# A change to a kernel

A Trainium2 kernel in Tile. Each change is traced through the code before it is run; then its result is given, and at the end why.

## The inputs

From the reference program:

~~~python
D_MODEL = 2048
BATCH = 1
SEQ = 1024
DEPTH = 1
D_MIX = D_MODEL
CONV_K = 4
S5_WIDTH = D_MIX // 4
S5_GROUP = 16
S5_NGROUPS = S5_WIDTH // S5_GROUP
S5_STATE = 64
S5_DT_MIN = 1e-3
S5_DT_MAX = 1e-1
ML_HEADS = 4
ML_DV = 192
ML_DQK = ML_DV // 2
ML_WIDTH = ML_HEADS * ML_DV
ML_QK_DIM = ML_HEADS * ML_DQK
ML_CHUNK = 64
SSD_WIDTH = D_MIX - S5_WIDTH - ML_WIDTH
SSD_HEADDIM = 64
SSD_HEADS = SSD_WIDTH // SSD_HEADDIM
SSD_GROUPS = 4
SSD_RATIO = SSD_HEADS // SSD_GROUPS
SSD_STATE = 128
SSD_CHUNK = 128
SSD_CONV_DIM = SSD_WIDTH + 2 * SSD_GROUPS * SSD_STATE
SSD_DT_MIN = 1e-3
SSD_DT_MAX = 1e-1
IN_SIZES = (S5_WIDTH, S5_WIDTH,
            2 * ML_QK_DIM, ML_WIDTH,
            ML_HEADS, ML_HEADS, ML_WIDTH,
            ML_WIDTH,
            SSD_CONV_DIM, SSD_HEADS, SSD_WIDTH)
N_IN = sum(IN_SIZES)
DEEPNORM_ALPHA = (2.0 * DEPTH) ** 0.25
DEEPNORM_BETA = (8.0 * DEPTH) ** -0.25
EPS = 1e-5
kernel_name = 'hybrid_s5_mlstm_ssd_parallel_heads'
~~~

The reference program's inputs, by name, type and shape:

~~~text
x: float32 [1, 1024, 2048]
w_in: float32 [1, 2048, 6676]
w_out: float32 [1, 2048, 2048]
ln_g: float32 [1, 2048]
ln_b: float32 [1, 2048]
s5_lambda_re: float32 [1, 32, 64]
s5_lambda_im: float32 [1, 32, 64]
s5_log_step: float32 [1, 32]
s5_b_re: float32 [1, 32, 64, 16]
s5_b_im: float32 [1, 32, 64, 16]
s5_c_re: float32 [1, 32, 16, 64]
s5_c_im: float32 [1, 32, 16, 64]
s5_d: float32 [1, 512]
s5_w_glu: float32 [1, 512, 512]
s5_b_glu: float32 [1, 512]
ml_conv_w: float32 [1, 4, 768]
ml_conv_b: float32 [1, 768]
ml_i_bias: float32 [1, 4]
ml_f_bias: float32 [1, 4]
ml_norm_g: float32 [1, 768]
ssd_conv_w: float32 [1, 4, 1792]
ssd_conv_b: float32 [1, 1792]
ssd_dt_bias: float32 [1, 12]
ssd_a_log: float32 [1, 12]
ssd_d: float32 [1, 12]
ssd_norm_g: float32 [1, 768]
~~~

## The kernel

This version passes the check below. Parts that the changes do not touch are left out, as marked.

~~~python
from contextlib import ExitStack, nullcontext
import concourse.bass as bass
import concourse.tile as tile
from concourse import mybir
from concourse.masks import make_identity
from concourse._compat import with_exitstack
F32 = mybir.dt.float32
F32R = mybir.dt.float32r
BF16 = mybir.dt.bfloat16
I32 = mybir.dt.int32
AF = mybir.ActivationFunctionType
ALU = mybir.AluOpType
PSUM = bass.MemoryType.PSUM
DRAM = bass.MemoryType.DRAM
P = 128
L = 1024
D = 2048
HT = 512
NK = 16
EPS = 1e-5
ALPHA = 2.0 ** 0.25
QSC = 96.0 ** -0.5
NEG = -1.0e30
NWARM = 8
NGB, NRB, NZ = 22, 7, 21
NGH, NRH = 27, 3
_W = dict(ssd_conv_w=56, ssd_conv_b=14, ml_conv_w=24, ml_conv_b=6, ssd_d=6, ssd_norm_g=6, ml_norm_g=6, s5_b_glu=4, s5_lre=32, s5_lim=32, s5_lst=32)
_COLS, NCOL = {}, 0
# ... lines 29 to 32 left out
def hybrid_trunk(ctx: ExitStack, tc: tile.TileContext, a: dict, out: bass.AP, dbg=None):
    nc = tc.nc
    pe, act, dve, pool, sync = nc.tensor, nc.scalar, nc.vector, nc.gpsimd, nc.sync
    cp = ctx.enter_context(tc.tile_pool(name="cp", bufs=1))
    xp = ctx.enter_context(tc.tile_pool(name="xp", bufs=8))
    wp = ctx.enter_context(tc.tile_pool(name="wp", bufs=3))
    pj = ctx.enter_context(tc.tile_pool(name="pj", bufs=4, space=PSUM))
    mx = ctx.enter_context(tc.tile_pool(name="mx", bufs=4, space=PSUM))
    dr = ctx.enter_context(tc.tile_pool(name="dr", bufs=1, space=DRAM))
    if dbg is not None:
        mixT = dbg
    else:
        mixT = dr.tile([D, L], F32, name="mixT", tag="mixT")
    def gt(name, shape=(P, HT), dtype=F32):
        return gp.tile(list(shape), dtype, name=name, tag="g")
    def pm(name):
        return mx.tile([P, HT], F32, name=name, tag="mx")
    ident = cp.tile([P, P], F32, name="ident")
    make_identity(nc, ident)
    tri = cp.tile([P, P], F32, name="tri")
    pool.memset(tri, 1.0)
    pool.affine_select(out=tri, in_=tri, pattern=[[1, P]], compare_op=ALU.is_ge, fill=0.0, base=0, channel_multiplier=-1)
    low = cp.tile([P, P], F32, name="low")
    pool.memset(low, 0.0)
    pool.affine_select(out=low, in_=low, pattern=[[1, P]], compare_op=ALU.is_ge, fill=NEG, base=0, channel_multiplier=-1)
    def causal(t):
        pool.affine_select(out=t, in_=t, pattern=[[0, 4], [1, P]], compare_op=ALU.is_ge, fill=0.0, base=0, channel_multiplier=-1)
    ones = cp.tile([P, P], F32, name="ones")
    pool.memset(ones, 1.0 / 768.0)
    sgn = cp.tile([P, 1], F32, name="sgn")
    pool.memset(sgn[0:64], 1.0)
    pool.memset(sgn[64:128], -1.0)
    cols = cp.tile([P, NCOL], F32, name="cols")
    def col(nm, shape=None):
        o, w = _COLS[nm]
        v = cols[:, o:o + w]
        return v if shape is None else v.rearrange("p (x y) -> p x y", x=shape)
    gbias = cp.tile([P, 20], F32, name="gbias")
    Gs = cp.tile([P, 2, 4, 20], F32, name="Gs")
    nega = cp.tile([P, 12], F32, name="nega")
# ... lines 73 to 76 left out
    def late_constants():
        sync.dma_start(out=cols, in_=a["cols"])
        sync.dma_start(out=gbias, in_=a["gate_bias"].partition_broadcast(P))
        sync.dma_start(out=nega, in_=a["ssd_a_log"].partition_broadcast(P))
        yield
        act.activation(out=nega, in_=nega, func=AF.Exp)
        dve.tensor_scalar_mul(nega, nega, -1.0)
        yield
    halo_s = cp.tile([P, 14, 3], F32, name="halo_s")
    halo_q = cp.tile([P, 6, 3], F32, name="halo_q")
    pool.memset(halo_s, 0.0)
    pool.memset(halo_q, 0.0)
    mcar = cp.tile([4, 1], F32, name="mcar")
    pool.memset(mcar, 0.0)
    rho = cp.tile([P, 32], F32, name="rho")
    rowd = [dr.tile([20, HT], F32, name=f"rowd{h}", tag=f"rowd{h}") for h in range(2)]
    def spread(h, row, nm, np_=P):
        t = gt(nm, (np_, HT))
        sync.dma_start(out=t, in_=rowd[h][row].partition_broadcast(np_))
        return t
    s5d = {}
    for nm in ("R", "O", "T"):
        s5d[nm] = dr.tile([8, P, HT], F32, name="s5" + nm, tag="s5" + nm)
    s5d["K"] = dr.tile([240, HT], F32, name="s5K", tag="s5K")
    og = dr.tile([L, 768], F32, name="og", tag="og")
    zg = dr.tile([L, 768], F32, name="zg", tag="zg")
    szd = dr.tile([768, L], F32, name="szd", tag="szd")
    vd = dr.tile([L, 768], F32, name="vd", tag="vd")
    s5d["u"] = dr.tile([L, HT], F32, name="s5u", tag="s5u")
    s5d["z"] = dr.tile([HT, L], F32, name="s5z", tag="s5z")
    class Background:
        def __init__(self):
            self.q, self.acc = [], 0.0
        def add(self, gen, rate=1.0):
            self.q.append((gen, rate))
        def tick(self):
            if not self.q:
                return
            self.acc += self.q[0][1]
            while self.acc >= 1.0 and self.q:
                self.acc -= 1.0
                if next(self.q[0][0], self) is self:
                    self.q.pop(0)
        def finish(self, gen):
            while any(g is gen for g, _ in self.q):
                for _ in self.q[0][0]:
                    pass
                self.q.pop(0)
        def drain(self):
            for g, _ in self.q:
                for _ in g:
                    pass
            self.q, self.acc = [], 0.0
    bg = Background()
    def split(raw, th, tl):
        act.copy(out=th, in_=raw)
        dve.tensor_sub(out=tl, in0=raw, in1=th.bitcast(F32))
    class Tokens:
        def __init__(self, src, nm, early=False):
            self.src, self.nm, self.h, self.l, self.early = src, nm, [], [], early
        def load(self, kk):
            assert kk == len(self.h)
            if self.early:
                self.load_early(kk)
                return
            r = rw.tile([P, 2, HT], F32, name=f"{self.nm}r{kk}", tag="wr")
            sync.dma_start(out=r, in_=self.src(kk))
            th = xp.tile([P, 2, HT], F32R, name=f"{self.nm}h{kk}", tag="xh")
            tl = xp.tile([P, 2, HT], F32R, name=f"{self.nm}l{kk}", tag="xl")
            split(r, th, tl)
            self.h.append(th)
            self.l.append(tl)
        def load_early(self, kk):
            th = xp.tile([P, 2, HT], F32R, name=f"{self.nm}h{kk}", tag="xh")
            tl = xp.tile([P, 2, HT], F32R, name=f"{self.nm}l{kk}", tag="xl")
            if kk == 0:
                W.begin()
            for i in range(2):
                r = gt(f"{self.nm}r{kk}{i}")
                sync.dma_start(out=r, in_=self.src(kk)[:, i])
                split(r, th[:, i], tl[:, i])
                if kk == 0:
                    W.piece(i)
            self.h.append(th)
            self.l.append(tl)
    def raw(src, shape, n):
        r = rw.tile(list(shape), F32, name=n, tag="wr")
        sync.dma_start(out=r, in_=src)
        return r
    class Chain:
        def __init__(self, src, shape, n):
            self.shape, self.n, self.c = shape, n, 0
            self.r = raw(src, shape, n + "r")
        def mix(self, src, op, rev=False, keep=None):
            q = raw(src, self.shape, f"{self.n}q{self.c}")
            self.c += 1
            i0, i1 = (q, self.r) if rev else (self.r, q)
            dve.tensor_tensor(out=self.r, in0=i0, in1=i1, op=op)
            if keep is not None:
                sync.dma_start(out=keep, in_=self.r)
    class Weights:
        def __init__(self):
            self.plan, self.ready, self.at, self.spare, self.chains = [], [], 0, set(), {}
        def emit(self):
            if self.at in self.spare:
                (src, shape), n = self.plan[self.at], f"w{self.at}"
                self.at += 1
                r = raw(src, shape, n + "r")
                th, tl = ([gt(f"{n}{x}{i}", dtype=F32R) for i in range(2)] for x in "hl")
                for i in range(2):
                    split(r[:, i], th[i], tl[i])
                self.ready.append((th, tl))
                return
            (src, shape, *more), n = self.plan[self.at], f"w{self.at}"
            before, after, key = more or ((), (), 0)
            if src is not None:
                self.chains[key] = Chain(src, shape, n)
            chain = self.chains[key]
            for m in before:
                chain.mix(*m)
            th, tl = self.parts()
            split(chain.r, th, tl)
            for m in after:
                chain.mix(*m)
            self.ready.append((th, tl))
        def parts(self):
            shape, n = list(self.plan[self.at][1]), f"w{self.at}"
            self.at += 1
            return wp.tile(shape, F32R, name=n + "h", tag="wh"), wp.tile(shape, F32R, name=n + "l", tag="wl")
        def begin(self):
            src, shape = self.plan[self.at]
            r = rw.tile(list(shape), F32, name=f"w{self.at}r", tag="wr")
            self.first = src, (r, *self.parts())
            self.ready.append(self.first[1][1:])
        def piece(self, i):
            src, (r, th, tl) = self.first
            sync.dma_start(out=r[:, i], in_=src[:, i])
            split(r[:, i], th[:, i], tl[:, i])
        def next(self, ahead=True):
            if not self.ready:
                self.emit()
            t = self.ready.pop(0)
            if ahead and not self.ready and self.at < len(self.plan):
                self.emit()
            return t
    W = Weights()
    def plan_c(t):
        W.plan += [(a["w_c"][t, u], (P, 8, P)) for u in range(2)]
    def plan_t(src, N):
        W.plan += [(src[u], (P, 2, N)) for u in range(8)]
    def proj_c(X, nm):
        ps = pj.tile([P, HT], F32, name=nm + "p", tag="pj")
        for u in range(2):
            wh, wl = W.next()
            for k in range(8):
                K = u * 8 + k
                x_h, x_l = X.h[K // 2][:, K % 2, :], X.l[K // 2][:, K % 2, :]
                pe.matmul(ps, lhsT=wh[:, k, :], rhs=x_h, start=(K == 0), stop=False)
                pe.matmul(ps, lhsT=wh[:, k, :], rhs=x_l, start=False, stop=False)
                pe.matmul(ps, lhsT=wl[:, k, :], rhs=x_h, start=False, stop=(K == 15))
            if u == 0:
                bg.tick()
        return ps
    def proj_pair(X, N, nm, evac, toks, lead):
        ps = {t: pj.tile([P, HT], F32, name=f"{nm}p{t}", tag="pj") for t in toks}
        units = []
        for i in range(8 + lead):
            if i < 8:
                units.append(W.next())
            for t, u in ((toks[0], i), (toks[1], i - lead)):
                if not 0 <= u < 8:
                    continue
                wh, wl = units[u]
                for k in range(2):
                    s_h, s_l = X.h[u][:, k, t * P:(t + 1) * P], X.l[u][:, k, t * P:(t + 1) * P]
                    o = ps[t][:, :N]
                    K = 2 * u + k
                    w_h, w_l = (wh[k], wl[k]) if isinstance(wh, list) else (wh[:, k, :], wl[:, k, :])
                    pe.matmul(o, lhsT=s_h, rhs=w_h, start=(K == 0), stop=False)
                    pe.matmul(o, lhsT=s_h, rhs=w_l, start=False, stop=False)
# ... lines 257 to 260 left out
    def proj_t(X, N, nm, evac, toks=(0, 1, 2, 3), before=None, after=None):
        ps = {t: pj.tile([P, HT], F32, name=f"{nm}p{t}", tag="pj") for t in toks}
        for u in range(8):
# ... lines 264 to 266 left out
            if u in (0, 7):
                order = [(t, k) for t in toks for k in range(2)]
            else:
                order = [(t, k) for k in range(2) for t in toks]
            for t, k in order:
                K = 2 * u + k
# ... lines 273 to 282 left out
    def conv(ps, halo, cw, cb, t, dest, nm):
        stg = sp.tile([P, 3 + HT], F32, name=nm + "st", tag="cst")
        act.copy(out=stg[:, 3:], in_=ps)
        pool.tensor_copy(out=stg[:, 0:3], in_=halo[:, t, :])
        pool.tensor_copy(out=halo[:, t, :], in_=stg[:, HT:HT + 3])
        c = gt(nm + "cv")
        dve.tensor_scalar(out=c, in0=stg[:, 0:HT], scalar1=cw[:, t, 0:1], scalar2=cb[:, t:t + 1], op0=ALU.mult, op1=ALU.add)
        for j in range(1, 4):
            dve.scalar_tensor_tensor(out=c, in0=stg[:, j:j + HT], scalar=cw[:, t, j:j + 1], in1=c, op0=ALU.mult, op1=ALU.add)
        act.activation(out=dest, in_=c, func=AF.Silu)
    def gates(h, G):
        n = f"gt{h}"
        V = G[:, :, 0:16]
        def s16(k):
            return sp.tile([P, 4, 16], F32, name=f"{n}{k}", tag=f"gs{k}", bufs=1)
        t, e, r, s, w, q = (s16(k) for k in "abcdef")
        dve.scalar_tensor_tensor(out=t, in0=V, scalar=-1.0, in1=V, op0=ALU.mult, op1=ALU.min)
        act.activation(out=e, in_=t, func=AF.Exp)
        dve.tensor_scalar_add(r, e, 2.0)
        dve.reciprocal(r, r)
        dve.tensor_mul(out=s, in0=e, in1=r)
        dve.tensor_mul(out=w, in0=s, in1=s)
        dve.tensor_scalar_mul(q, w, 1.0 / 15.0)
        for c in (13.0, 11.0, 9.0, 7.0, 5.0, 3.0):
            dve.scalar_tensor_tensor(out=q, in0=q, scalar=1.0 / c, in1=w, op0=ALU.add, op1=ALU.mult)
        dve.scalar_tensor_tensor(out=q, in0=q, scalar=1.0, in1=s, op0=ALU.add, op1=ALU.mult)
        dve.tensor_scalar_mul(q, q, 2.0)
        DT = sp.tile([P, 4, 12], F32, name=n + "DT", tag="DT")
        LC = gt(n + "LC", (P, 4, 68))
        pool.memset(LC, 0.0)
        dve.scalar_tensor_tensor(out=DT, in0=G[:, :, 0:12], scalar=0.0, in1=q[:, :, 0:12], op0=ALU.max, op1=ALU.add)
        dve.scalar_tensor_tensor(out=LC[:, :, 32:36], in0=G[:, :, 12:16], scalar=0.0, in1=q[:, :, 12:16], op0=ALU.min, op1=ALU.subtract)
        dve.tensor_tensor(out=LC[:, :, 0:12], in0=DT, in1=nega.unsqueeze(1).to_broadcast([P, 4, 12]), op=ALU.mult)
        dve.tensor_copy(out=LC[:, :, 64:68], in_=G[:, :, 16:20])
        return DT, LC
    def cumulate(h, LC):
        n = f"cu{h}"
        ps = pm(n + "cs")
        pe.matmul(ps[:, :144], lhsT=tri, rhs=LC[:, :, 0:36], start=True, stop=True)
        NC = sp.tile([P, 4, 36], F32, name=n + "NC", tag="NC")
        dve.tensor_scalar_mul(NC.rearrange("p c k -> p (c k)"), ps[:, :144], -1.0)
        pr = pm(n + "r")
        for c in range(4):
            pe.matmul(pr[0:36, c * P:(c + 1) * P], lhsT=LC[:, c, 0:36], rhs=tri, start=True, stop=True)
        ac = gt(n + "ac", (12, HT))
        act.copy(out=ac, in_=pr[0:12, :])
        sync.dma_start(out=rowd[h][0:12], in_=ac)
        b = gt(n + "b", (4, HT))
        act.copy(out=b, in_=pr[32:36, :])
        pt = pm(n + "t")
        for c in range(4):
            pe.transpose(pt[0:68, c * P:(c + 1) * P], LC[:, c, :], ident)
        lf = gt(n + "lf", (4, HT))
        act.copy(out=lf, in_=pt[32:36, :])
        ir = gt(n + "ir", (4, HT))
        act.copy(out=ir, in_=pt[64:68, :])
        return NC, b, lf, ir
    def ssd_super(h, sgp, tiles, gx, ys):
        n = f"s{h}{sgp}"
        DT, NC = gx
        xs, BT, CT = tiles[0:3], tiles[3:5], tiles[5:7]
        dtx = hp.tile([P, 4, 6, 64], F32, name=n + "dx", tag="dx")
        Bt, cbs = [None] * 2, [None] * 2
        pbs, Es, Ms, Cs = {}, {}, {}, {}
        wdx, Ss = {}, {}
        El = hp.tile([P, 6, 4], F32, name=n + "El", tag="El", bufs=2)
        def xt(cs):
            for c in cs:
                pt = pm(n + f"xt{c}")
                for t in range(3):
                    pe.transpose(pt[:, t * P:(t + 1) * P], xs[t][:, c * P:(c + 1) * P], ident)
                dve.tensor_tensor(out=dtx[:, c], in0=pt[:, :384].rearrange("p (a b) -> p a b", b=64),
                                  in1=DT[:, c, 6 * sgp:6 * sgp + 6].unsqueeze(2).to_broadcast([P, 6, 64]), op=ALU.mult)
        def cbt(gg):
            cb = pm(n + f"cb{gg}")
            for c in range(4):
                sl = slice(c * P, (c + 1) * P)
                pe.matmul(cb[:, sl], lhsT=BT[gg][:, sl], rhs=CT[gg][:, sl], start=True, stop=True)
            cbs[gg] = gt(n + f"cbs{gg}")
            act.copy(out=cbs[gg], in_=cb)
            causal(cbs[gg])
            bt = pm(n + f"bt{gg}")
            for c in range(4):
                sl = slice(c * P, (c + 1) * P)
                pe.transpose(bt[:, sl], BT[gg][:, sl], ident)
            Bt[gg] = gt(n + f"Bt{gg}")
            act.copy(out=Bt[gg], in_=bt)
        def fetch(k):
            pbs[k] = spread(h, 6 * sgp + k, n + f"A{k}")
        def sel(k):
            Es[k] = gt(n + f"E{k}")
            act.activation(out=Es[k], in_=pbs[k], func=AF.Exp)
            act.copy(out=El[:, k, :], in_=Es[k][:, 127::P])
            if k < 5:
                fetch(k + 1)
        def mask(k):
            hd, gg = 6 * sgp + k, k // 3
            Lm = pbs.pop(k)
            for c in range(4):
                sl = slice(c * P, (c + 1) * P)
                dve.tensor_scalar(out=Lm[:, sl], in0=Lm[:, sl], scalar1=NC[:, c, hd:hd + 1], scalar2=0.0, op0=ALU.add, op1=ALU.min)
            act.activation(out=Lm, in_=Lm, func=AF.Exp)
            if k % 3 == 0:
                wdx[gg] = hp.tile([P, 4, 3, 64], F32, name=n + f"wd{gg}", tag="wd", bufs=2)
            nw = 3 if h == 1 else 4
            dve.tensor_tensor(out=wdx[gg][:, 0:nw, k % 3, :], in0=dtx[:, 0:nw, k, :],
                              in1=Lm[:, 127:(nw - 1) * P + 128:P].unsqueeze(2).to_broadcast([P, nw, 64]), op=ALU.mult)
            dve.tensor_tensor(out=Lm, in0=Lm, in1=cbs[gg], op=ALU.mult)
            Ms[k] = Lm
            dve.tensor_tensor(out=Es[k], in0=Es[k], in1=CT[gg], op=ALU.mult)
            Cs[k] = Es[k]
        def states(gg):
            g = 2 * sgp + gg
            car = st_s[:, g * 192:(g + 1) * 192]
            S = [None if h == 0 else car]
            St = hp.tile([P, 3, 192], F32, name=n + f"S{gg}", tag="S", bufs=2)
            for c in range(4):
                if h == 1 and c == 3:
                    break
                stp = pm(n + f"sp{gg}{c}")
                pe.matmul(stp[:, :192], lhsT=Bt[gg][:, c * P:(c + 1) * P], rhs=wdx[gg][:, c].rearrange("p r d -> p (r d)"), start=True, stop=True)
                o = St[:, c, :] if c < 3 else car
                if S[c] is None:
                    dve.tensor_copy(out=o, in_=stp[:, :192])
                else:
                    for r in range(3):
                        sl = slice(64 * r, 64 * r + 64)
                        dve.scalar_tensor_tensor(out=o[:, sl], in0=S[c][:, sl], scalar=El[:, 3 * gg + r, c:c + 1], in1=stp[:, sl], op0=ALU.mult, op1=ALU.add)
                S.append(o)
            Ss[gg] = S
        def ypair(t):
            y = pm(n + f"y{t}")
            ks = (2 * t, 2 * t + 1)
            for c in range(4):
                sl = slice(c * P, (c + 1) * P)
                for q, k in enumerate(ks):
                    pe.matmul(y[64 * q:64 * q + 64, sl], lhsT=dtx[:, c, k, :], rhs=Ms[k][:, sl], start=(c == 0), stop=False, skip_group_check=True)
            for c in range(4):
                sl = slice(c * P, (c + 1) * P)
                for q, k in enumerate(ks):
                    S = Ss[k // 3][c]
                    if S is not None:
                        pe.matmul(y[64 * q:64 * q + 64, sl], lhsT=S[:, 64 * (k % 3):64 * (k % 3) + 64], rhs=Cs[k][:, sl], start=False, stop=True, skip_group_check=True)
            yt = gt(n + f"yt{t}")
            dve.scalar_tensor_tensor(out=yt, in0=xs[t], scalar=d_col[:, 3 * sgp + t:3 * sgp + t + 1], in1=y, op0=ALU.mult, op1=ALU.add)
            ys.append(yt)
        xt((0, 1))
        fetch(0)
# ... lines 431 to 478 left out
        ps = pm(f"ms{h}")
        pe.matmul(ps, lhsT=ones, rhs=sm, start=True, stop=True)
# ... lines 481 to 490 left out
    def ml_gates(h, G, NC, b, lf, ir, res):
        n = f"mg{h}"
        m = gt(n + "m", (4, HT))
        dve.tensor_tensor_scan(out=m, data0=lf, data1=ir, initial=mcar, op0=ALU.add, op1=ALU.max)
        mst = sp.tile([4, 4], F32, name=n + "mst", tag="mst")
        pool.tensor_copy(out=mst[:, 0:1], in_=mcar)
        pool.tensor_copy(out=mst[:, 1:4], in_=m[:, P - 1:3 * P:P])
        pool.tensor_copy(out=mcar, in_=m[:, HT - 1:HT])
        A = gt(n + "A", (4, HT))
        dve.tensor_tensor(out=A, in0=b, in1=m, op=ALU.subtract)
        sync.dma_start(out=rowd[h][12:16], in_=A)
        A2 = gt(n + "A2", (4, HT))
        ms = mst.unsqueeze(2).to_broadcast([4, 4, P])
        dve.tensor_tensor(out=A2.rearrange("p (c k) -> p c k", k=P), in0=A.rearrange("p (c k) -> p c k", k=P), in1=ms, op=ALU.add)
        sync.dma_start(out=rowd[h][16:20], in_=A2)
        Bj = sp.tile([P, 4, 4], F32, name=n + "Bj", tag="mBj")
        dve.tensor_tensor(out=Bj, in0=G[:, :, 16:20], in1=NC[:, :, 32:36], op=ALU.add)
        yield
        yield
        mt = pm(n + "mt")
        for c in range(4):
            pe.transpose(mt[:, 4 * c:4 * c + 4], m[:, c * P:(c + 1) * P], ident[0:4, 0:4])
        em = sp.tile([P, 16], F32, name=n + "em", tag="mem")
        act.activation(out=em, in_=mt[:, 0:16], func=AF.Exp, scale=-1.0)
        res += [Bj, em]
    def relay(dst, src, t):
        r = t * P
        while r < (t + 1) * P:
            hd = r // 96
            e = min((hd + 1) * 96, (t + 1) * P)
            act.dma_start(out=dst[hd][r - hd * 96:e - hd * 96, :], in_=src[r - t * P:e - t * P, :])
            r = e
    def ml_mix(h, qT, kT, mlg, res):
# ... lines 524 to 526 left out
        msq = sp.tile([P, 16], F32, name=n + "msq", tag="msq")
        dec = sp.tile([96, 4, 4], F32, name=n + "dec", tag="mdec")
        Dm, qs, Pm, wk = [None] * 4, [None] * 4, [None] * 4, [None] * 4
        sprd = {}
        def fetch(hd):
            sprd[hd] = spread(h, 16 + hd, n + f"A2{hd}", 96), spread(h, 12 + hd, n + f"A{hd}")
        def scores(hd):
            E, Dm[hd] = sprd.pop(hd)
            act.activation(out=E, in_=E, func=AF.Exp)
            for c in range(4):
                sl = slice(c * P, (c + 1) * P)
                dve.scalar_tensor_tensor(out=Dm[hd][:, sl], in0=Dm[hd][:, sl], scalar=Bj[:, c, hd:hd + 1], in1=low, op0=ALU.add, op1=ALU.min)
            act.activation(out=Dm[hd], in_=Dm[hd], func=AF.Exp)
            pool.tensor_copy(out=dec[:, hd, :], in_=E[:, P - 1:HT:P])
            dve.scalar_tensor_tensor(out=E, in0=qT[hd], scalar=QSC, in1=E, op0=ALU.mult, op1=ALU.mult)
            qs[hd] = E
# ... lines 543 to 581 left out
        for hd in range(1, 4):
# ... lines 583 to 594 left out
        den = sp.tile([P, 16], F32, name=n + "den", tag="mden")
# ... lines 596 to 598 left out
        nd = sp.tile([P, 16], F32, name=n + "nd", tag="mnd")
# ... lines 600 to 602 left out
        t1 = sp.tile([P, 16], F32, name=n + "t1", tag="mt1")
# ... lines 604 to 628 left out
    def mf_tile(h, hg, t):
        pt = pm(f"mf{h}{t}")
        for c in range(4):
            pe.transpose(pt[:, c * P:(c + 1) * P], hg[c][t // 3][:, (t % 3) * P:(t % 3 + 1) * P], ident)
        o = gt(f"mo{h}{t}")
        dve.tensor_scalar_mul(o, pt, mg_col[:, t:t + 1])
        sync.dma_start(out=mixT[HT + t * P:HT + (t + 1) * P, h * HT:(h + 1) * HT], in_=o)
        yield
    def s5_setup():
        cur = [None, HT, 0]
        def st(shape=(P, 32), dtype=F32):
# ... lines 640 to 651 left out
        mul, add, sub = ALU.mult, ALU.add, ALU.subtract
        MAGIC = 12582912.0
        def ts(o, i, s1, o1, s2=None, o2=None):
            if s2 is None:
                dve.tensor_scalar(out=o, in0=i, scalar1=s1, scalar2=None, op0=o1)
            else:
                dve.tensor_scalar(out=o, in0=i, scalar1=s1, scalar2=s2, op0=o1, op1=o2)
        def stt(o, i, s1, o1, j, o2):
            dve.scalar_tensor_tensor(out=o, in0=i, scalar=s1, in1=j, op0=o1, op1=o2)
        def tt(o, i, j, op, eng=dve):
            eng.tensor_tensor(out=o, in0=i, in1=j, op=op)
        def rnd(o, i, scale=1.0):
            ts(o, i, scale, mul, MAGIC, add)
            ts(o, o, MAGIC, sub)
# ... lines 666 to 681 left out
        def cmul(ore, oim, are, aim, bre, bim, t):
            tt(t[0], are, bre, mul)
            tt(t[1], aim, bim, mul)
            tt(t[2], are, bim, mul)
            tt(t[3], aim, bre, mul)
            tt(ore, t[0], t[1], sub)
            tt(oim, t[2], t[3], add)
        lre, lim, lst = col("s5_lre"), col("s5_lim"), col("s5_lst")
        b1, b2, c1, c2 = (gt("s5" + nm, (P, 32, 16)) for nm in ("b1", "b2", "c1", "c2"))
        for t_, nm in ((b1, "s5_b1"), (b2, "s5_b2"), (c1, "s5_c1"), (c2, "s5_c2")):
# ... lines 692 to 708 left out
        th = st()
# ... lines 710 to 751 left out
        def pw(o0, o1, a0, a1, b):
            w = o1 - o0
            bb = lambda t_: t_[:, b:b + 1, :].to_broadcast([P, w, 32])
            cmul(pdr[:, o0:o1, :], pdi[:, o0:o1, :], pdr[:, a0:a1, :], pdi[:, a0:a1, :], bb(pdr), bb(pdi), [t_[:, 0:w, :] for t_ in tmp])
# ... lines 756 to 788 left out
        def norm(cr, ci, t):
            tt(t[0], cr, cr, mul)
            tt(t[1], ci, ci, mul)
            tt(t[0], t[0], t[1], add)
            ts(t[0], t[0], -0.5, mul, 1.5, add)
            tt(cr, cr, t[0], mul)
            tt(ci, ci, t[0], mul)
# ... lines 796 to 798 left out
        for _ in range(3):
# ... lines 800 to 812 left out
        def grow(cr, ci, k, w, by_r, by_i):
            dve.tensor_copy(out=mr, in_=by_r)
            dve.tensor_copy(out=mi, in_=by_i)
            norm(mr, mi, (q1, q2))
            m3 = lambda t_: t_.unsqueeze(1).to_broadcast([P, w, 32])
            cmul(cr[:, k:k + w, :], ci[:, k:k + w, :], cr[:, k - w:k, :], ci[:, k - w:k, :], m3(mr), m3(mi), [t_[:, 0:w, :] for t_ in tw])
# ... lines 819 to 832 left out
        act.copy(out=f1[0:64], in_=bfr[0:64])
        act.copy(out=f1[64:128], in_=bfi[64:128])
        act.copy(out=f2_[0:64], in_=bfi[0:64])
        act.copy(out=f2_[64:128], in_=bfr[64:128])
        act.mul(a2[0:64], afi[0:64], -1.0)
        act.copy(out=a2[64:128], in_=afi[64:128])
# ... lines 839 to 886 left out
    def s5_batch(sb, gT, ctx_):
        n = f"s5m{sb}"
        bt, hf = sb // 2, sb % 2
        def ld(nm):
            t_ = gt(n + nm)
            sync.dma_start(out=t_, in_=s5d[nm][sb])
            return t_
        def ld_half(nm, r0):
            t_ = gt(n + nm)
            for q in (0, 64):
                sync.dma_start(out=t_[q:q + 64], in_=s5d["T"][sb, r0:r0 + 64])
            return t_
# ... lines 899 to 906 left out
        R = ld("R")
        yield
        ps = pm(n + "U")
        for g in range(4):
            pe.transpose(ps[:, g * P:(g + 1) * P], up[:, g * P:(g + 1) * P], ident)
        U = gt(n + "U")
        act.copy(out=U, in_=ps)
# ... lines 914 to 918 left out
        A = pm(n + "b")
# ... lines 920 to 923 left out
        act.copy(out=As[64:128], in_=A[0:64])
# ... lines 925 to 933 left out
        act.copy(out=ws[64:128], in_=w[0:64])
# ... lines 935 to 940 left out
        O = ld("O")
        M = gt(n + "M", (P, 8, 64))
        K = s5d["K"]
# ... lines 944 to 947 left out
        ps = pm(n + "y")
# ... lines 949 to 954 left out
        Y = ctx_["Y"]
# ... lines 956 to 969 left out
    def s5_mix(gT):
        for b in range(4):
            gT.append([gt(f"gT{b}{h}") for h in range(2)])
        ctxs = [{} for _ in range(4)]
        gens = [s5_batch(sb, gT, ctxs[sb // 2]) for sb in range(8)]
        live, t = [], 0
        while gens or live:
            if gens and t % 2 == 0:
                live.append(gens.pop(0))
            live = [g for g in live if next(g, live) is not live]
            t += 1
            yield
    def glu_split(h, gT, gs):
        gs += [[], []]
        for k in range(4):
            th, tl = (zp.tile([P, HT], F32R, name=f"gg{x}{h}{k}", tag="state") for x in "hl")
            split(gT[k][h], th, tl)
            gs[0].append(th)
            gs[1].append(tl)
            if k % 2:
                yield
    def glu(h, gT, gs):
        gh, gl = gs
        for u in range(2):
            wh, wl = W.next()
            for nn in range(2):
                nb = 2 * u + nn
                ps = pj.tile([P, HT], F32, name=f"glu{h}{nb}", tag="pj")
# ... lines 998 to 1010 left out
    GN, GC = [HT, 404, HT], [(26, 27), (28, 29), (20, 21), (22, 23), (24, 25)]
    sub, add = ALU.subtract, ALU.add
    def right(src, shape, n, early):
        k = dr.tile(list(shape), F32, name=n, tag=n)
        r = {1: (src(0, 0), shape), 2: (src(1, 0), shape), 5: (src(0, 1), shape, ((src(0, 0), sub),), (), n),
             3: (src(1, 1), shape, (), (), n), 7: (src(1, 1), shape, ((src(0, 1), sub),), (), n), 37: (None, shape, ((src(0, 1), sub),), (), n)}
        if early:
            r[6] = None, shape, ((src(1, 1), sub, True),), ((src(1, 0), sub, False, k),), n
            r[4] = k, shape
        else:
            r[6] = None, shape, ((src(1, 1), sub, True, k),), (), n
            r[4] = k, shape, ((src(1, 0), sub),), (), n
        return r
# ... lines 1024 to 1027 left out
    STAGES = ((1,), (2,), (5, 6), (3, 7), (4,))
    both = lambda i, j, jj: [(i, 0), (i, 1), (j, 0), (j, 1), (i, 2), (jj, 2), (i, 3), (i, 4), (jj, 3), (jj, 4)]
    CSEQ = both(5, 6, 6) + both(3, 37, 37) + [(i, g) for i in (4, 1, 2) for g in range(5)]
# ... lines 1031 to 1034 left out
    xs = [{i: dr.tile([P, 2, HT], F32, name=f"xs{i}{u}", tag=f"xs{i}{u}") for i in (5, 6, 3, 7)} for u in range(4)]
    xq = lambda h, k, u: a["xT"][h, 4 * k + u]
    class Operand:
        def __init__(self, i):
            self.i, self.h, self.l = i, [], []
        def put(self, r):
            n = f"p{self.i}{len(self.h)}"
            th = xp.tile([P, 2, HT], F32R, name=n + "h", tag="xh")
            tl = xp.tile([P, 2, HT], F32R, name=n + "l", tag="xl")
            split(r, th, tl)
            self.h.append(th)
            self.l.append(tl)
        def load(self, u):
            assert u == len(self.h)
            src = xs[u][self.i] if self.i in (3, 5, 6, 7) else xq(*{1: (0, 0), 2: (0, 1), 4: (1, 1)}[self.i], u)
            self.put(raw(src, (P, 2, HT), f"p{self.i}{u}r"))
    def aside_1():
        for u in range(4):
            c = Chain(xq(0, 0, u), (P, 2, HT), f"xc{u}")
            c.mix(xq(1, 0, u), sub, False, xs[u][7])
            yield
    def aside_2(X5):
        for u in range(4):
            c = Chain(xq(1, 0, u), (P, 2, HT), f"xd{u}")
            c.mix(xq(1, 1, u), add)
            X5.put(c.r)
            yield
            c.mix(xq(0, 0, u), sub, False, xs[u][6])
            yield
    def aside_3():
        for u in range(4):
            yield
            c = Chain(xs[u][6], (P, 2, HT), f"xe{u}")
            c.mix(xq(0, 1, u), sub, True, xs[u][3])
            yield
            yield
    def aside_4():
        for u in range(4):
            yield
            yield
            c = Chain(xq(1, 0, u), (P, 2, HT), f"xf{u}")
            c.mix(xq(1, 1, u), add, False, xs[u][5])
            yield
# ... lines 1078 to 1097 left out
    def put_c(g, half, blk, c):
        t = GC[g][blk]
        act.activation(out=c, in_=c, func=AF.Silu)
        cols_ = slice(half * HT, (half + 1) * HT)
        if t >= 26:
            act.dma_start(out=s5d["z"][(t - 26) * P:(t - 25) * P, cols_], in_=c)
        else:
            act.dma_start(out=szd[(t - 20) * P:(t - 19) * P, cols_], in_=c)
    def block():
# ... lines 1107 to 1111 left out
        def new(n):
            count.append(n)
            return gt(n) if NZ < len(count) <= 24 else zp.tile([P, HT], F32, name=n, tag="state")
        def plus(o, x, y, op=add):
            dve.tensor_tensor(out=o, in0=x, in1=y, op=op)
# ... lines 1117 to 1171 left out
        def tick():
            bg.tick()
            if aside and next(aside[0], aside) is aside:
                aside.pop(0)
        def unit(i, X, g, u, ps, w):
            wh, wl = w
            N = GN[g]
            order = [(t, k) for t in range(4) for k in range(2)] if u == 3 or u == 0 and (i, g) != (1, 0) else [(t, k) for k in range(2) for t in range(4)]
            for t, k in order:
                K = 2 * u + k
# ... lines 1182 to 1188 left out
        def banks(i, g, p):
            return [p.tile([P, HT], F32, name=f"b{i}{g}{t}", tag="pj" if p is pj else "mx") for t in range(4)]
# ... lines 1191 to 1194 left out
        def ahead(sg, g, i, u):
            if sg == (1,) and g == 1:
                ops[2].load(u)
            elif sg == (2,) and g == 2:
                ops[6].load(u)
            elif sg == (5, 6) and (g, i) == (2, 6):
                ops[3].load(u)
                ops[7].load(u)
            elif sg == (3, 7) and (g, i) == (2, 3):
                ops[4].load(u)
            elif sg == (4,) and g == 1:
                cops[5].load(u)
            elif sg == (4,) and g == 2:
                cops[6].load(u)
        for sg in STAGES:
            if sg == (2,):
                aside.append(aside_2(ops[5]))
            if sg == (5, 6):
                aside.append(aside_3())
            if sg == (3, 7):
                aside.append(aside_4())
                bg.q = [(q, 0.46) for q, _ in bg.q]
            for g in range(3):
                if sg == (5, 6):
                    ps = {5: banks(5, g, pj), 6: banks(6, g, mx)}
                    for u in range(4):
# ... lines 1221 to 1223 left out
                        ahead(sg, g, 6, u)
                else:
                    for i in sg:
                        ps = banks(i, g, pj)
                        for u in range(4):
# ... lines 1229 to 1231 left out
                            ahead(sg, g, i, u)
                if sg == (1,) and g == 0:
                    aside.append(aside_1())
        bg.finish(setup)
        gT, gs = [], ([], [])
# ... lines 1237 to 1242 left out
        for i, g in CSEQ:
            X = cops[i]
            ps = pj.tile([P, HT], F32, name=f"b{i}c{g}", tag="pj")
# ... lines 1246 to 1263 left out
    def sg_tiles(sgp):
        return [3 * sgp + i for i in range(3)] + [6 + 2 * sgp, 7 + 2 * sgp] + [10 + 2 * sgp, 11 + 2 * sgp]
    for _ in range(2):
        W.plan += [(a["w_glu"][u], (P, 4, 256)) for u in range(2)]
    for h in range(2):
        for t in range(14, 20):
            plan_c(t)
        for t in sg_tiles(0):
            plan_c(t)
        for t in sg_tiles(1)[:3]:
            plan_c(t)
        plan_t(a["w_x4"], HT)
    for nb in (0, 1, 2, 3, 0, 1, 2, 3, 3):
        plan_t(a["w_out"][nb], HT)
    W.spare = {len(W.plan) - 8 + i for i in (3, 4, 5)}
    def half(h, X, Xn):
        for t in range(4):
            sync.dma_start(out=vx[:, t, :, 0:192], in_=vd[h * HT + t * P:h * HT + (t + 1) * P, :].rearrange("p (a b) -> p a b", b=192))
        yg, mlg, mm, gx = [], [], [], []
        def pre():
            G = Gs[:, h]
            DT, LC = gates(h, G)
            yield
            yield
            NC, b, lf, ir = cumulate(h, LC)
            gx.extend([DT, NC])
            yield
            yield from ml_gates(h, G, NC, b, lf, ir, mlg)
        bg.add(pre(), 1.5)
        qT = [gt(f"qT{h}{i}", (96, HT)) for i in range(4)]
        kT = [gt(f"kT{h}{i}", (96, HT)) for i in range(4)]
        for t in range(6):
            ps = proj_c(X, f"qk{h}_{t}")
            dst = gt(f"qk{h}_{t}")
            conv(ps, halo_q, cw_q, cb_q, t, dst, f"qc{h}{t}")
            relay(qT if t < 3 else kT, dst, t % 3)
            bg.tick()
        def finish_conv(ps, t):
            dst = gt(f"xc{h}_{t}")
            conv(ps, halo_s, cw_s, cb_s, t, dst, f"xb{h}{t}")
            return dst
        def xbc(ts):
            tiles = []
            for t in ts:
                tiles.append(finish_conv(proj_c(X, f"xbc{h}_{t}"), t))
                bg.tick()
            return tiles
        mix = ml_mix(h, qT, kT, mlg, mm)
        bg.add(mix, 1.8)
        tiles = xbc(sg_tiles(0))
        bg.add(ml_finish(h, mm), 2.0)
        bg.add(ssd_super(h, 0, tiles, gx, yg), 2.0)
        tiles = xbc(sg_tiles(1)[:3])
        ts = sg_tiles(1)[3:]
        ps = [pj.tile([P, HT], F32, name=f"xbc{h}_{t}p", tag="pj") for t in ts]
        for u in range(8):
            wh, wl = W.next()
            order = [(q, k) for q in range(4) for k in range(2)] if u in (0, 7) else [(q, k) for k in range(2) for q in range(4)]
            for q, k in order:
                K, sl = 2 * u + k, slice(q * P, (q + 1) * P)
                x_h, x_l = X.h[u][:, k, :], X.l[u][:, k, :]
                pe.matmul(ps[q], lhsT=wh[:, k, sl], rhs=x_h, start=(K == 0), stop=False)
                pe.matmul(ps[q], lhsT=wh[:, k, sl], rhs=x_l, start=False, stop=False)
                pe.matmul(ps[q], lhsT=wl[:, k, sl], rhs=x_h, start=False, stop=(K == 15))
                if K == 15:
                    tiles.append(finish_conv(ps[q], ts[q]))
            Xn.load(u)
            bg.tick()
        bg.finish(mix)
        bg.add(ssd_super(h, 1, tiles, gx, yg), 2.0)
        bg.add(ssd_finish(h, yg), 2.0)
    lng, lnb = [], []
    def ln_stats(h, t, st):
        mv = sp.tile([P, 2], F32, name=f"mv{h}{t}", tag="mv")
        dve.bn_aggr(out=mv, in_=st[t])
        rs = sp.tile([P, 1], F32, name=f"lrs{h}{t}", tag="lrs")
        dve.tensor_scalar_add(rs, mv[:, 1:2], EPS)
        act.activation(out=rs, in_=rs, func=AF.Sqrt)
        dve.reciprocal(rs, rs)
        return mv, rs
    def layer_norm(h, t, r, st, ready=None):
        mv, rs = ready or ln_stats(h, t, st)
        for nb in range(4):
            o = r[t][nb]
            dve.scalar_tensor_tensor(out=o, in0=o, scalar=mv[:, 0:1], in1=lng[nb], op0=ALU.subtract, op1=ALU.mult)
            dve.scalar_tensor_tensor(out=o, in0=o, scalar=rs, in1=lnb[nb], op0=ALU.mult, op1=ALU.add)
            sync.dma_start(out=out[h * HT + t * P:h * HT + (t + 1) * P, nb * HT:(nb + 1) * HT], in_=o)
            yield
    def outproj(h, X, Xn):
        r = [[None] * 4 for t in range(4)]
        st = [sp.tile([P, 4, 6], F32, name=f"bst{h}{t}", tag=f"bst{t}") for t in range(4)]
        for nb in range(4):
            xn = {}
            def residual(ts):
                for t in ts:
                    xn[t] = gt(f"xn{h}{nb}{t}")
                    sync.dma_start(out=xn[t], in_=a["x"][h * HT + t * P:h * HT + (t + 1) * P, nb * HT:(nb + 1) * HT])
            def ev(t, ps):
                r[t][nb] = gt(f"r{h}{t}{nb}")
                with tc.high_priority() if h == 1 and nb == 3 else nullcontext():
                    dve.scalar_tensor_tensor(out=r[t][nb], in0=xn[t], scalar=ALPHA, in1=ps, op0=ALU.mult, op1=ALU.add)
                    dve.bn_stats(out=st[t][:, nb, :], in_=r[t][nb])
            if h == 1 and nb == 3:
                residual((0, 1))
                proj_t(X, HT, f"op{h}{nb}a", ev, toks=(0, 1))
                residual((2, 3))
                bg.add(layer_norm(h, 0, r, st))
# ... lines 1371 to 1379 left out
                def after(u):
                    if u == 2:
                        residual(range(4))
                    if h == 0 and nb == 3:
                        Xn.load(u)
                proj_t(X, HT, f"op{h}{nb}", ev, after=after)
            if h == 0 and nb == 2:
                bg.drain()
                for j in range(4):
                    for lst, nm in ((lng, "ln_g"), (lnb, "ln_b")):
                        t_ = rp.tile([P, HT], F32, name=f"{nm}{j}", tag="ln") if len(lng) + len(lnb) < 7 else gt(f"{nm}{j}")
# ... lines 1391 to 1396 left out
    X = [Tokens(lambda kk, h=h: a["xT"][h, kk], f"x{h}") for h in range(2)] + [Tokens(mixsrc(h), f"y{h}") for h in range(2)]
    with tc.tile_pool(name="gb", bufs=NGB) as gp, tc.tile_pool(name="rb", bufs=NRB) as rw, tc.tile_pool(name="zp", bufs=NZ) as zp:
        warm = gt("warm", dtype=BF16)
        dve.memset(warm, 0.0)
        wps = mx.tile([P, HT], F32, name="warmp", tag="mx")
        for _ in range(NWARM):
            pe.matmul(wps, lhsT=warm[:, 0:P], rhs=warm, start=True, stop=True)
        X[0] = block()
    gp = ctx.enter_context(tc.tile_pool(name="gh", bufs=NGH))
    rw = ctx.enter_context(tc.tile_pool(name="rh", bufs=NRH))
    sp = ctx.enter_context(tc.tile_pool(name="sp", bufs=2))
    hp = ctx.enter_context(tc.tile_pool(name="hp", bufs=1))
    st_s = hp.tile([P, 768], F32, name="st_s")
    with tc.tile_pool(name="vp", bufs=1) as vp:
        st_m = vp.tile([96, 4, 193], F32, name="st_m")
        vx = vp.tile([P, 4, 4, 193], F32, name="vx")
# ... lines 1413 to 1415 left out
    rp = ctx.enter_context(tc.tile_pool(name="rp", bufs=7))
    outproj(0, X[2], X[3])
    outproj(1, X[3], None)
_OFF = dict(s5u=0, s5z=512, qk=1024, v=1792, i=2560, f=2564, o=2568, mz=3336, xbc=4104, dt=5896, sz=5908)
# ... lines 1420 to 1430 left out
    def tm(m):
        return np.ascontiguousarray(m.reshape(8, 2, P, m.shape[1]).transpose(0, 2, 1, 3))
# ... lines 1433 to 1448 left out
    def dup(v):
        return np.concatenate([v.T, v.T], 0)
    def stack(u, v):
        return np.ascontiguousarray(np.concatenate([u, v], 1).transpose(1, 0, 2))
# ... lines 1453 to 1470 left out
_ORDER = ["x", "xT", "w_c", "w_gv", "w_gt", "w_x4", "w_out", "w_glu", "gate_bias", "ssd_a_log", "cols",
          "s5_b1", "s5_b2", "s5_c1", "s5_c2", "s5_d", "ln_g", "ln_b"]
def kernel(**inputs):
# ... lines 1474 to 1481 left out
    for name in _ORDER:
        v = _np.ascontiguousarray(laid[name])
        arrays[f"in_{name}_dram"] = v
        args[name] = nc.dram_tensor(f"in_{name}_dram", v.shape, _mybir.dt.from_np(v.dtype), kind="ExternalInput").ap()
    o = nc.dram_tensor("out_0_dram", (L, D), F32, kind="ExternalOutput").ap()
# ... lines 1487 to 1491 left out
~~~

## The check

Each version is built for the chip and then run in the instruction-level simulator with its race detector on. The run must end, and the outputs must be finite and agree with the reference within bounds. A version can fail by a data race, a semaphore race, a deadlock, NaN or inf, wrong values, a read of memory that it has not written, or a refusal by the build. The simulator fills memory that was never written with NaN and refuses most reads of bytes that still belong to an earlier tile. Tile gives a tile its slot at its first write; tiles of one tag take their slots in the order in which the code first writes them, while other ready work may be reordered; a deadlock over slots is found when the kernel is built. The race detector takes semaphore waits and drains, with what follows from them, as order. Queue order serves between TensorE's matmuls and transposes, except in the row-tile case below; on another engine it does not order a compute instruction's write after an earlier compute instruction's read, whatever the distance. It also counts as data races, when nothing orders them, two engines on one PSUM bank and 32-partition quadrant, reads included; two matmuls from different row tiles of one tiling mode into one bank and quadrant; and two Pool instructions in which different Q7 cores both read or both write the same 16 partitions, the cores being counted from each operand's start partition. A wait on an engine's compute instruction covers its earlier compute instructions. Most reads of SBUF or PSUM bytes last written under another tensor's name are refused, padding included.

## Change 1, to the kernel above

~~~diff
--- before.py
+++ after.py
@@ -179,15 +179,27 @@
             self.plan, self.ready, self.at, self.spare, self.chains = [], [], 0, set(), {}
         def emit(self):
             if self.at in self.spare:
-                (src, shape), n = self.plan[self.at], f"w{self.at}"
+                (src, shape, _, low_), n = self.plan[self.at], f"w{self.at}"
                 self.at += 1
                 r = raw(src, shape, n + "r")
                 th, tl = ([gt(f"{n}{x}{i}", dtype=F32R) for i in range(2)] for x in "hl")
                 for i in range(2):
-                    split(r[:, i], th[i], tl[i])
+                    act.copy(out=th[i], in_=r[:, i])
+                    sync.dma_start(out=tl[i].bitcast(F32), in_=low_[:, i])
                 self.ready.append((th, tl))
                 return
             (src, shape, *more), n = self.plan[self.at], f"w{self.at}"
+            if more and more[0] in ("keep", "kept"):
+                r = raw(src, shape, n + "r")
+                th, tl = self.parts()
+                if more[0] == "keep":
+                    split(r, th, tl)
+                    sync.dma_start(out=more[1], in_=tl.bitcast(F32))
+                else:
+                    act.copy(out=th, in_=r)
+                    sync.dma_start(out=tl.bitcast(F32), in_=more[1])
+                self.ready.append((th, tl))
+                return
             before, after, key = more or ((), (), 0)
             if src is not None:
                 self.chains[key] = Chain(src, shape, n)
@@ -220,10 +232,19 @@
                 self.emit()
             return t
     W = Weights()
+    lows = {}
+    def plan_low(key, src, shape):
+        if key in lows:
+            W.plan.append((src, shape, "kept", lows[key]))
+        else:
+            lows[key] = dr.tile(list(shape), F32, name=f"low{key}", tag=f"low{key}")
+            W.plan.append((src, shape, "keep", lows[key]))
     def plan_c(t):
-        W.plan += [(a["w_c"][t, u], (P, 8, P)) for u in range(2)]
-    def plan_t(src, N):
-        W.plan += [(src[u], (P, 2, N)) for u in range(8)]
+        for u in range(2):
+            plan_low(f"c{t}_{u}", a["w_c"][t, u], (P, 8, P))
+    def plan_t(nm, src, N):
+        for u in range(8):
+            plan_low(f"{nm}{u}", src[u], (P, 2, N))
     def proj_c(X, nm):
         ps = pj.tile([P, HT], F32, name=nm + "p", tag="pj")
         for u in range(2):
@@ -286,7 +307,7 @@
         pool.tensor_copy(out=stg[:, 0:3], in_=halo[:, t, :])
         pool.tensor_copy(out=halo[:, t, :], in_=stg[:, HT:HT + 3])
         c = gt(nm + "cv")
-        dve.tensor_scalar(out=c, in0=stg[:, 0:HT], scalar1=cw[:, t, 0:1], scalar2=cb[:, t:t + 1], op0=ALU.mult, op1=ALU.add)
+        act.activation(out=c, in_=stg[:, 0:HT], func=AF.Identity, scale=cw[:, t, 0:1], bias=cb[:, t:t + 1])
         for j in range(1, 4):
             dve.scalar_tensor_tensor(out=c, in0=stg[:, j:j + HT], scalar=cw[:, t, j:j + 1], in1=c, op0=ALU.mult, op1=ALU.add)
         act.activation(out=dest, in_=c, func=AF.Silu)
@@ -380,14 +401,13 @@
             Lm = pbs.pop(k)
             for c in range(4):
                 sl = slice(c * P, (c + 1) * P)
-                dve.tensor_scalar(out=Lm[:, sl], in0=Lm[:, sl], scalar1=NC[:, c, hd:hd + 1], scalar2=0.0, op0=ALU.add, op1=ALU.min)
-            act.activation(out=Lm, in_=Lm, func=AF.Exp)
+                act.activation(out=Lm[:, sl], in_=Lm[:, sl], func=AF.Exp, bias=NC[:, c, hd:hd + 1])
             if k % 3 == 0:
                 wdx[gg] = hp.tile([P, 4, 3, 64], F32, name=n + f"wd{gg}", tag="wd", bufs=2)
             nw = 3 if h == 1 else 4
             dve.tensor_tensor(out=wdx[gg][:, 0:nw, k % 3, :], in0=dtx[:, 0:nw, k, :],
                               in1=Lm[:, 127:(nw - 1) * P + 128:P].unsqueeze(2).to_broadcast([P, nw, 64]), op=ALU.mult)
-            dve.tensor_tensor(out=Lm, in0=Lm, in1=cbs[gg], op=ALU.mult)
+            dve.scalar_tensor_tensor(out=Lm, in0=Lm, scalar=1.0, in1=cbs[gg], op0=ALU.min, op1=ALU.mult)
             Ms[k] = Lm
             dve.tensor_tensor(out=Es[k], in0=Es[k], in1=CT[gg], op=ALU.mult)
             Cs[k] = Es[k]
@@ -1272,9 +1292,9 @@
             plan_c(t)
         for t in sg_tiles(1)[:3]:
             plan_c(t)
-        plan_t(a["w_x4"], HT)
+        plan_t("x", a["w_x4"], HT)
     for nb in (0, 1, 2, 3, 0, 1, 2, 3, 3):
-        plan_t(a["w_out"][nb], HT)
+        plan_t(f"o{nb}_", a["w_out"][nb], HT)
     W.spare = {len(W.plan) - 8 + i for i in (3, 4, 5)}
     def half(h, X, Xn):
         for t in range(4):
~~~

### Trace

1. The diff, hunk by hunk.
- `emit`, spare branch: unpacks four fields. `th[i]` comes from `act.copy`, and `tl[i]` (tag "g", F32R) is now written by a sync DMA from the DRAM tile `low_` through `bitcast(F32)`.
- `emit`, new branch: "keep" splits as before and stores `tl` to DRAM. "kept" copies `th` and loads `tl` (tag "wl") by DMA. Tags "wr", "wh", "wl".
- `plan_low`, `plan_c`, `plan_t`: one DRAM tile per key, tag `low{key}`. `plan_t` takes a name.
- `conv`: the first tap moves from VectorE to ScalarE Identity with pointer scale and bias.
- `mask`: the add and the `min` with 0 are removed, and Exp takes `NC` as bias per chunk. A `min` with 1.0 is fused into the multiply by `cbs[gg]`.
- The two `plan_t` calls get the names "x" and `o{nb}_`.

2. Does every plan entry unpack? `begin` does `src, shape = self.plan[self.at]`, which needs two fields. It is called only from `load_early`, and the printed `Tokens(...)` calls leave `early` False. Entries from `right` have a tuple as third field, and comparing a tuple with "keep" is False, so they fall to the old path. The `w_glu` entries keep two fields and `more` is empty. Other callers of `plan_c` or `plan_t` may sit in left-out lines, which are not guessed at.

3. Keys and their order. For h = 0, `plan_c` covers t = 14..19, then `sg_tiles(0)` = 0, 1, 2, 6, 7, 10, 11, then 3, 4, 5. That is 16 distinct t and 32 keys, plus x0..x7, so 40 "keep" entries. h = 1 repeats them as "kept" with the same `src`. For `w_out`, nb = 0..3 are "keep", and the next 0, 1, 2, 3 and the final 3 are "kept". A key such as "o0_3" cannot collide with "c0_1" or "x3". The spare indices are len−8+3, +4, +5, inside the last nb = 3 group, so they are "kept" four-field entries. `low_[:, i]` is [128, 512], matching `gt`.

4. Is each DRAM low written before it is read? The write is `sync.dma_start(out=more[1], in_=tl.bitcast(F32))`, covering the whole tile. `emit` walks `self.at` upward, so it is traced 40 entries earlier (32 or more for `w_out`) than the read `in_=more[1]`, under the same tile name. One queue does not order a DMA's write and then another DMA's read of it; the order comes from the read-after-write dependency Tile records on the pool tile, which becomes a completion wait. The store reads `tl` after `tensor_sub` and delays the release of the "wl" slot. It needs no slot itself, so no cycle is added.

5. Is the DMA into an F32R tile legal? The Trainium skill, "DMA: Bandwidth & Descriptors", says a float32r destination always casts and casting is for the GpSimd queue only. Both sides here are F32 because of `tl.bitcast(F32)`, so no cast is asked for. The matmul then reads the tile as F32R although its last writer named it F32. Whether the build checks that, the Trainium skill does not say. This stays open as a possible refusal. The bits equal those the earlier `tensor_sub` wrote.

6. `conv`. `func(scale * in + bias)` with `scale=cw[:, t, 0:1]`, `bias=cb[:, t:t + 1]` is the same affine as the removed `tensor_scalar`. Both are [128, 1] SBUF fp32 operands. The ScalarE neighbours are `act.copy(out=stg[:, 3:], ...)` before it and the Silu after it. The new instruction reads `stg[:, 0:HT]`, written by that copy and by the Pool halo copy, both tracked dependencies on `stg`. Only the rounding differs, one fused step instead of two.

7. `mask`, what enters Exp. `pbs[k]` is row `6*sgp + k` of `rowd[h]` broadcast to all partitions. That row comes from `pr = LC[:, c, 0:36].T @ tri`, the running sum cum[i] of `DT * nega` within a 128-token chunk, along the free axis. `NC` is −cum[j] on partition j. So the argument at (j, i) is cum[i] − cum[j]. Since `DT` ≥ 0 and `nega` = −exp(a_log) < 0, cum falls with position. For i ≥ j the argument is ≤ 0. For i < j it is positive and equals the sum of dt·|A| over tokens i+1..j.

8. The removed line `scalar2=0.0, ... op1=ALU.min` clamped that positive half to 0 before Exp. Now Exp receives it raw. The corner is j = 127, i = 0, a sum over 127 tokens. fp32 exp overflows above about 88.7, which takes a mean dt·|A| of 88.7 / 127 ≈ 0.70 per token.

9. Is 0.70 reached? `DT` is softplus of `G[:, :, 0:12]`, a projection of the token plus a bias. The constants put the base dt between `SSD_DT_MIN` 1e-3 and `SSD_DT_MAX` 1e-1, and the projection's spread raises the mean of a convex softplus. The values of `ssd_a_log` are not printed. With |A| running up to 12 or 16 across heads, as is usual for this layer, a head with |A| = 10 needs mean dt of 0.07. With base dt 0.05 and a unit-variance projection the mean is near 0.08, giving about 100. There are 12 heads and 8 chunks, so at least one overflow is likely but not proven. The output of `act.activation(out=Lm[:, sl], ...)` then holds +inf in the lower-left corner.

10. Where the inf goes. `wdx` reads `Lm[:, 127:...:P]`, columns 127, 255, 383, 511 (the first three for h = 1). There i = 127 ≥ j, so the argument is ≤ 0 up to rounding, and the values are finite. Next, `op0=ALU.min` with 1.0 comes before `op1=ALU.mult`: min(inf, 1) = 1, times `cbs[gg]`, where `causal` has filled 0 for i < j, gives 0. So `Ms[k]` is finite and equals the old value, because min(exp(x), 1) = exp(min(x, 0)). The final outputs would be right. The inf exists only in `Lm` between the Exp and the clamp, and the full tile is read as `in0` with it. That is an inf on the way.

11. Ordering in `mask`. Four ScalarE in-place activations on disjoint column blocks, after `sel` read `pbs[k]` on the same engine, are ordered by tile dependencies. `NC` (VectorE-written, "NC" tag) gains a ScalarE reader, [128, 1] in SBUF. The calling order in `ssd_super` is left out. No PSUM use or SBUF tag size changes.

12. Weighing. The weight caching closes on the keep-before-kept order, leaving the F32 write into an F32R matmul operand as an open build risk that would be met first if it exists. The unclamped Exp does not depend on the schedule, only on the input values, and the estimate in step 9 puts it over the fp32 limit. A pass needs either no overflow or an intermediate inf that is tolerated until `op0=ALU.min` removes it. The forecast is an inf met in `Lm` in `mask`, with a pass second and a build refusal third.

Verdict before the run: it produces NaN or inf (chance of passing: 36 in 100).

### Result

The version produced NaN or inf.

~~~text
NonfiniteError: dt.float32@s00A0_8040_set:[[512, 128], [1, 128]]_acted has 2472 nonfinite elements, 15.087890625%
~~~

## Trying a fix

Steps 7 to 10 found it. The 2472 nonfinite elements, 15.087890625% of 128 × 128, match one chunk of the per-chunk Exp in `mask`. The pattern's 512 is `HT`, a `Lm` row. Adding `low` before Exp bounds i < j and keeps the `NC` bias on ScalarE.

~~~diff
--- before.py
+++ after.py
@@ -400,4 +400,5 @@
             hd, gg = 6 * sgp + k, k // 3
             Lm = pbs.pop(k)
+            dve.tensor_tensor(out=Lm.rearrange("p (c k) -> p c k", k=P), in0=Lm.rearrange("p (c k) -> p c k", k=P), in1=low.unsqueeze(1).to_broadcast([P, 4, P]), op=ALU.add)
             for c in range(4):
                 sl = slice(c * P, (c + 1) * P)
~~~

For i < j the argument becomes about -1e30 and Exp gives 0; `cbs[gg]` was already 0 there. For i ≥ j, `low` adds exactly 0, so the columns read by `wdx` keep their values. `ml_mix` already passes `low` values through Exp. No slot or PSUM bank is added, and Tile orders the in-place add. What remains is a later fault in the kept low weights or in rounding, which the first stop may have hidden. A pass is likely. Chance of passing: 87 in 100.

The patched version passed the check.

The run confirms that bounding the masked half before Exp cures the fault; the patched version was not run on a chip. It gives back one whole-tile VectorE add per head, while the bias stays on ScalarE. For i ≥ j nothing clamps the argument at 0 before `wdx` reads it, so rounding may leave a value just above 1. The cached low weights passed with the rest, and no run tested them alone.

## Why change 1 failed

The rule comes from the message: a nonfinite activation result stops the run, whatever a later `min` would do. Before the change, `op0=ALU.add, op1=ALU.min` against 0.0 kept Exp's argument from being positive. By the code's arithmetic the later `min` and the `causal` fill would remove the inf, so likely only the checker objects. What ScalarE returns for such inputs and how VectorE's `min` treats it on a chip is not run.

The trace in hindsight. The forecast was right, decided by steps 7 and 8. Step 2 slips: entries 1 and 2 from `right`, and 4 with `early`, have two fields, not a tuple as third field; `more` is then empty and they take the old path all the same. Step 9 rested on a guess, since `ssd_a_log` is not printed. The result settles it: a head already overflows in one block. If the nonfinite elements fill a corner, its side is near 70, so overflow begins at a distance of roughly 58 tokens, a mean dt·|A| near 1.5, well above the 0.70 needed. The question step 12 left open is settled too: the intermediate inf is not tolerated. The second doubt, step 5's DMA into `tl.bitcast(F32)`, did not stop the build and stands in the patched version, which passed the simulator; that says nothing about a chip. Steps 2 and 11 rested partly on left-out lines.

To carry over. When a clamp is moved from before an Exp to after it, bound the Exp's argument over the whole tile, including the half that a causal mask later zeroes, against about 88.7 for fp32.
